# A change to a kernel

A Trainium2 kernel in raw Bass. Each change is traced through the code before it is run; then its result is given, and at the end why.

## The inputs

From the reference program:

~~~python
D_MODEL = 1024
BATCH = 1
SEQ = 1024
DEPTH = 1
NORM_EPS = 1e-6
GLA_HEADS = 4
GLA_DK = 64
GLA_DV = 128
GLA_GATE_RANK = 16
GLA_GATE_TEMP = 16.0
GLA_CHUNK = 64
GLA_KW = GLA_HEADS * GLA_DK
GLA_VW = GLA_HEADS * GLA_DV
HGRN_HEADS = 4
HGRN_DIM = 128
HGRN_CHUNK = 64
HGRN_W = HGRN_HEADS * HGRN_DIM
SSM_D_INNER = D_MODEL
SSM_HEAD_DIM = 64
SSM_HEADS = SSM_D_INNER // SSM_HEAD_DIM
SSM_GROUPS = 4
SSM_STATE = 128
SSM_CONV = 4
SSM_CHUNK = 128
SSM_CONV_DIM = SSM_D_INNER + 2 * SSM_GROUPS * SSM_STATE
N_BRANCHES = 3
MOE_GROUPS = 4
MOE_EXPERTS_PER_GROUP = 8
MOE_EXPERTS = MOE_GROUPS * MOE_EXPERTS_PER_GROUP
MOE_TOP_K = 2
MOE_FF = 512
MOE_BLOCK = 128
IN_SPLITS = (GLA_KW, GLA_KW, GLA_VW, GLA_GATE_RANK, GLA_VW,
             HGRN_W, HGRN_W, HGRN_W, HGRN_W,
             SSM_D_INNER, SSM_CONV_DIM, SSM_HEADS,
             N_BRANCHES * D_MODEL)
kernel_name = "hybrid_gla_hgrn2_ssd_hmoe"
~~~

The reference program's inputs, by name, type and shape:

~~~text
x: float32 [1, 1024, 1024]
norm1_w: float32 [1, 1024]
w_in: float32 [1, 1024, 9760]
gla_gk_up: float32 [1, 16, 256]
gla_gk_bias: float32 [1, 256]
gla_norm_w: float32 [1, 512]
hgrn_lb_logits: float32 [1, 512]
hgrn_norm_w: float32 [1, 512]
ssm_conv_w: float32 [1, 4, 2048]
ssm_conv_b: float32 [1, 2048]
ssm_dt_bias: float32 [1, 16]
ssm_a_log: float32 [1, 16]
ssm_d: float32 [1, 16]
ssm_norm_w: float32 [1, 1024]
w_br_gla: float32 [1, 512, 1024]
w_br_hgrn: float32 [1, 512, 1024]
w_br_ssm: float32 [1, 1024, 1024]
w_out: float32 [1, 1024, 1024]
norm2_w: float32 [1, 1024]
router_group_w: float32 [1, 1024, 4]
router_group_b: float32 [1, 4]
router_expert_w: float32 [1, 1024, 32]
router_expert_b: float32 [1, 32]
moe_w_gate: float32 [1, 32, 1024, 512]
moe_w_up: float32 [1, 32, 1024, 512]
moe_w_down: float32 [1, 32, 512, 1024]
final_norm_w: float32 [1024]
~~~

## The kernel

This version passes the check below. Parts that the changes do not touch are left out, as marked.

~~~python
import math
from contextlib import ExitStack
import numpy as np
import concourse.bass as bass
from concourse import mybir
F32 = mybir.dt.float32
F32R = mybir.dt.float32r
I32 = mybir.dt.int32
U32 = mybir.dt.uint32
U8 = mybir.dt.uint8
ALU = mybir.AluOpType
ACT = mybir.ActivationFunctionType
AX = mybir.AxisListType
P = 128
T = 1024
D = 1024
CH = 128
NCH = T // CH
KT = D // P
# ... lines 20 to 25 left out
N_EXPERTS, FF = 32, 512
# ... lines 27 to 31 left out
COL = {}
_at = 0
for _name, _w in WIDTHS.items():
    COL[_name] = _at
# ... lines 36 to 47 left out
    def sem(name):
        made.append(ctx.enter_context(nc.semaphore(name)))
        return made[-1]
# ... lines 51 to 53 left out
class Chain:
    def __init__(self, eng, sem):
        self.eng, self.sem, self.base, self.n = eng, sem, 0, 0
    def link(self, ins):
        self.n += 1
        ins.then_inc(self.sem, 1)
        self.eng.wait_ge(self.sem, self.base + self.n)
# ... lines 61 to 65 left out
def norm1_and_decays(nc, io, dr, ident, h_hi, h_lo, w_raw, w_hi, w_lo):
# ... lines 67 to 73 left out
    with ExitStack() as ctx:
        sb = lambda name, shape, dt=F32: ctx.enter_context(nc.sbuf_tensor(name, shape, dt))
        sem = semaphores(nc, ctx)
# ... lines 77 to 180 left out
        def _(pool):
            nc.gpsimd.memset(ident[:], 0.0).then_inc(ident0, 1)
# ... lines 183 to 192 left out
            nc.gpsimd.tensor_tensor(v_lo[:], v_raw[:], v_hi[:].bitcast(F32), ALU.subtract).then_inc(v_split, 1)
            for i in range(len(PAIRS)):
# ... lines 195 to 198 left out
                nc.gpsimd.tensor_copy(w_hi[b][:], w_raw[b][:]).then_inc(pool_own, 1)
                pool.wait_ge(pool_own, 3 + i)
                nc.gpsimd.tensor_tensor(w_lo[b][:], w_raw[b][:], w_hi[b][:].bitcast(F32), ALU.subtract).then_inc(w_split, 1)
        @block.scalar
        def _(act):
# ... lines 204 to 206 left out
            def upper_part(c):
                act.wait_ge(hf_ready, c + 1)
                nc.scalar.copy(h_hi[:, :, c * CH:(c + 1) * CH], h_f[c % 2][:]).then_inc(hi_ready, 1)
# ... lines 210 to 251 left out
        def _(dve):
# ... lines 253 to 255 left out
            def rest(c):
                dve.wait_ge(hi_ready, c + 1)
                nc.vector.tensor_tensor(h_lo[:, :, c * CH:(c + 1) * CH], h_f[c % 2][:],
                                        h_hi[:, :, c * CH:(c + 1) * CH].bitcast(F32), ALU.subtract).then_inc(h_ready, 1)
# ... lines 260 to 275 left out
            nc.vector.tensor_scalar(lb[:, 3, :], lb[:, 2, :], -1.0, 1.0, ALU.mult, ALU.add).then_inc(oml_ready, 1)
# ... lines 277 to 280 left out
            def to_abs(q):
# ... lines 282 to 285 left out
                if q == 0:
                    own.link(nc.vector.tensor_copy(glow[:], acc[0][0:GLA_RANK, :]))
                    r = slice(DT, DT + 16)
                    nc.vector.tensor_scalar(xs[b][r, :], acc[0][r, :], dt_bias[r, :], None, ALU.add).then_inc(acc_free, 1)
                    dve.wait_ge(acc_free, 1)
                else:
# ... lines 292 to 294 left out
                    else:
                        nc.vector.tensor_scalar(xs[b][:], acc[q % 3][:], gk_bias[:, q - HF_T - 1:q - HF_T], None,
                                                ALU.add).then_inc(acc_free, 1)
# ... lines 298 to 300 left out
            for q in range(N_CHAIN):
# ... lines 302 to 309 left out
                if q == 0:
# ... lines 311 to 313 left out
                    nc.vector.tensor_tensor_scan(cum[b][r, :], seg0[r, :], xs[b][r, :], 0.0, ALU.mult, ALU.add).then_inc(cum_ready, 1)
                    continue
                own.link(nc.vector.scalar_tensor_tensor(ld[b][:], xs[b][:], 0.0, ab[b][:], ALU.min, ALU.subtract))
                if q <= HF_T:
                    if q >= 3:
                        dve.wait_ge(keys_stored[b], 16 * ((q - 1) // 2))
                    nc.vector.tensor_tensor(keys[b][:], ld[b][:], xs[b][:], ALU.subtract).then_inc(karg_ready, 1)
# ... lines 321 to 323 left out
                nc.vector.tensor_tensor_scan(cum[b][:], seg0[:], ld[b][:], 0.0, ALU.mult, ALU.add).then_inc(cum_ready, 1)
        @block.tensor
        def _(pe):
# ... lines 327 to 346 left out
            def pair(i, q):
                pe.wait_ge(w_split, i + 1)
                for a in range(2):
# ... lines 350 to 353 left out
                    ws = slice(a * P, (a + 1) * P)
                    tile(q + a, w_hi[i % 2][:, :, ws], w_lo[i % 2][:, :, ws])
            for i in range(HF_T // 2):
                pair(i, 1 + 2 * i)
            for g in range(GK_T):
                q = 1 + HF_T + g
                pe.wait_ge(acc_free, q - 2)
                for half in range(2):
                    hs = slice(half * 512, half * 512 + 512)
                    ins = nc.tensor.matmul(acc[q % 3][:, hs], gk_up[:, g * P:(g + 1) * P], glow[:, hs], start=True, stop=True)
# ... lines 364 to 376 stand in the diff
    with ExitStack() as ctx:
        sb = lambda name, shape, dt=F32: ctx.enter_context(nc.sbuf_tensor(name, shape, dt))
        sem = semaphores(nc, ctx)
# ... lines 380 to 390 left out
        stored = [sem(f"stored{b}") for b in range(2)]
        pad_ready = sem("pad_ready")
# ... lines 393 to 398 stand in the diff
            for t, (col, kind, dram) in enumerate(HEAD):
                body(t, t % 2, 0, t // 2, col, kind, dram)
# ... lines 401 to 422 left out
        def _(pool):
            def body(t, b, j, turn, col, kind, dram):
# ... lines 425 to 429 left out
                pool.sem_inc(passed, 1)
                nc.gpsimd.tensor_copy(w_hi[b][:], w_raw[b][:]).then_inc(hi_ready, 1)
# ... lines 432 to 440 stand in the diff
                if kind == "conv":
                    nc.scalar.copy(u[b][:, :, PAD:PAD + T], ps[b][:].rearrange("p (a t) -> p a t", t=T)).then_inc(u_ready, 1)
# ... lines 443 to 445 left out
                if kind == "conv":
# ... lines 447 to 463 left out
        def _(dve):
# ... lines 465 to 470 left out
            with dve.Fori(0, pairs // 2) as i:
                own.turn(i, 2 * 2 * (SSM_CONV - 1))
                for b in range(2):
# ... lines 474 to 477 left out
                    for k in range(SSM_CONV):
                        for a in range(2):
# ... lines 480 to 484 left out
                            if k < SSM_CONV - 1:
                                own.link(ins) if a == 1 else ins.then_inc(own.sem, 1)
# ... lines 487 to 489 left out
        def _(pe):
            def body(t, b, j, turn, col, kind, dram):
# ... lines 492 to 494 left out
                hi, lo = w_hi[b], w_lo[b]
# ... lines 496 to 511 left out
            steps(pe, body)
LATE_T = WIDTHS["gates"] // P
# ... lines 514 to 520 stand in the diff
    NS = NL + 2
    CT = 6
    QT = 8
    NH = GLA_HEADS + HG_HEADS
    N_PAR = 5
    HALF = P // 2
    GH = SSM_HEADS // SSM_GROUPS
    LAST = NCH - 1
    with ExitStack() as ctx:
        sb = lambda name, shape, dt=F32: ctx.enter_context(nc.sbuf_tensor(name, shape, dt))
        sem = semaphores(nc, ctx)
        many = lambda n, name, shape, dt=F32: [sb(f"{name}{b}", shape, dt) for b in range(n)]
# ... lines 533 to 538 left out
        ex = many(3, "ex", [P, CT * CH])
        k_lv, q_lv = many(2, "k_lv", [P, CT * CH]), many(2, "q_lv", [P, QT * HALF])
        score = sb("score", [P, NH * CH])
        state = sb("state", [P, CT, P])
# ... lines 543 to 545 left out
        bT = sb("bT", [P, SSM_GROUPS, P])
        hst = sb("hst", [P, SSM_HEADS, SSM_HD])
# ... lines 548 to 555 stand in the diff
        mask_d = sb("mask_d", [P, 4 * CH], U8)
        tri = sb("tri", [P, CH])
        mean_a, mean_b = sb("mean_a", [P, P]), sb("mean_b", [P, P])
        eps = sb("eps", [P, 1])
        nw, nw_s, d_col = sb("nw", [P, NH]), sb("nw_s", [P, 8]), sb("d_col", [P, 8])
        psum = ctx.enter_context(nc.psum_tensor("psum", [P, 8, 512], F32))
# ... lines 562 to 568 stand in the diff
        qk_loaded = [sem(f"qk_loaded{b}") for b in range(2)]
        tok_loaded = sem("tok_loaded")
# ... lines 571 to 586 left out
        l_loaded = [sem(f"l_loaded{b}") for b in range(2)]
        l_hi_ready = sem("l_hi_ready")
        l_split = sem("l_split")
        l_done = sem("l_done")
        l_evicted = sem("l_evicted")
# ... lines 592 to 602 left out
        o_ready = sem("o_ready")
# ... lines 604 to 622 left out
        wdarg_ready = sem("wdarg_ready")
        small_ready = sem("small_ready")
# ... lines 625 to 630 stand in the diff
        sq2_ready = sem("sq2_ready")
        ms2_ready = sem("ms2_ready")
# ... lines 633 to 639 left out
        turns = lambda c: c // 2 + 1
        @block.sync
        def _(sp):
# ... lines 643 to 655 left out
            def load_bc(c):
                sp.dma_start(bc_in[:], tiles(dr["xbc"][1024:2048], c)).then_inc(bc_loaded, 16)
# ... lines 658 to 660 left out
            def load_x(c):
                sp.dma_start(x_in[:], tiles(dr["xbc"][0:1024], c)).then_inc(x_loaded, 16)
# ... lines 663 to 666 left out
            def load_eb(c):
                for a in range(2):
                    sp.dma_start(eb_in[a * HALF:(a + 1) * HALF, :, :],
                                 dr["b_ssm"][a::2, c * CH:(c + 1) * CH].unsqueeze(0).to_broadcast([HALF, 8, CH])).then_inc(eb_loaded, 16)
# ... lines 671 to 694 left out
            for c in range(NCH):
                n = c + 1
                if n < NCH:
                    sp.wait_ge(inter_ready, c + 1)
                    load_bc(n)
                    sp.wait_ge(inter_used, c + 1)
# ... lines 701 to 703 left out
                    sp.wait_ge(intra_ready, 2 * c + 2)
# ... lines 705 to 721 left out
        def _(pool):
# ... lines 723 to 725 left out
            for lv, h in enumerate(LEVELS):
                nb = CH // (2 * h)
                if lv:
                    pool.wait_ge(mask_ready, lv)
# ... lines 730 to 746 left out
            def dec(c, lv):
                i, at = NE * c + lv, b_in[c % 2]
                if lv == 0:
                    pool.wait_ge(b_loaded[c % 2], 16 * turns(c))
# ... lines 751 to 753 left out
                if lv < NL:
                    h = LEVELS[lv]
                    view = at[:].rearrange("p a (n w) -> p (a n) w", w=2 * h)
                    nc.gpsimd.tensor_tensor(out.rearrange("p (n w) -> p n w", w=2 * h), view,
                                            view[:, :, h - 1:h].to_broadcast([P, CT * CH // (2 * h), 2 * h]),
                                            ALU.subtract).then_inc(d_ready, 1)
                else:
                    nc.gpsimd.tensor_tensor(out.rearrange("p (a w) -> p a w", w=CH),
                                            at[:, :, CH - 1:CH].to_broadcast([P, CT, CH]), at[:], ALU.subtract).then_inc(d_ready, 1)
            def x_weighted(c):
                pool.wait_ge(small_ready, c + 1)
                pool.wait_ge(intra_ready, 2 * c + 2)
                nc.gpsimd.tensor_tensor(xdt[:], xdt[:], wd[c % 2][:, 1, :].unsqueeze(2).to_broadcast([P, SSM_HEADS, SSM_HD]),
                                        ALU.mult).then_inc(xw_ready, 1)
            for c in range(NCH):
                for lv in range(NE):
                    dec(c, lv)
                    if lv == 2 and c:
                        x_weighted(c - 1)
        @block.scalar
# ... lines 774 to 793 stand in the diff
                if h % 2 and t + 2 < LATE_T:
                    late_hi(t + 2)
                if h % 2 == 0 and h >= 2 and t + 3 < LATE_T:
                    late_load(t + 3)
            def relative(c, lv):
                i, h = NE * c + lv, LEVELS[lv]
                act.wait_ge(d_ready, i + 1)
                e = ex[i % 3][:].rearrange("p (n w) -> p n w", w=2 * h)
                nc.scalar.activation(e[:, :, 0:h], e[:, :, 0:h], ACT.Exp, scale=-1.0)
                nc.scalar.activation(e[:, :, h:2 * h], e[:, :, h:2 * h], ACT.Exp).then_inc(e_ready, 1)
# ... lines 804 to 808 left out
            def ssm_squares(c):
# ... lines 810 to 812 left out
                nc.scalar.activation(yb, yt[:], ACT.Square).then_inc(sq2_ready, 1)
            def ssm_scale(c):
                act.wait_ge(ms2_ready, c + 1)
                nc.scalar.activation(flat(rs2[:]), mid_ps[:, 0:512], ACT.Ln, bias=eps[:]).then_inc(ms2_read, 1)
                act.wait_ge(ms2_read, c + 1)
# ... lines 818 to 831 stand in the diff
                nc.scalar.activation(wd[b][:, 2, :], wmat[:, :, CH - 1], ACT.Exp)
                nc.scalar.activation(eb_in[:], eb_in[:], ACT.Exp).then_inc(small_ready, 1)
                def differences(heads):
# ... lines 835 to 852 stand in the diff
                nc.scalar.copy(flat(bT[:]), ssm_ps).then_inc(bT_ready, 1)
                i = NE * c + NL
# ... lines 855 to 858 left out
                nc.scalar.copy(flat(k_in[b][:]), mid_ps[:, 0:CT * P]).then_inc(kT_ready, 1)
                late(h0 + 3)
                act.wait_ge(o_ready, c + 1)
                if c:
                    act.wait_ge(ya_stored, 16 * c)
# ... lines 864 to 874 stand in the diff
            act.wait_ge(tok_ps_ready, 1)
            nc.scalar.copy(tok[:].rearrange("p c a h -> p (c a h)"), ssm_ps[:, 0:NCH * 2 * SSM_HEADS]).then_inc(tok_ready, 1)
            late(1)
            late(2)
# ... lines 879 to 884 stand in the diff
            gla_hgrn_scale(LAST)
            ssm_squares(LAST)
            for h in range(PREFIX + PER_CHUNK * NCH, LATE_H):
                late(h)
                if h == PREFIX + PER_CHUNK * NCH:
                    ssm_scale(LAST)
# ... lines 891 to 893 left out
        def _(dve):
            own = Chain(dve, dve_own)
# ... lines 896 to 902 stand in the diff
                    late_lo(h // 2 + 2)
            nc.vector.memset(eps[:], EPS).then_inc(eps_ready, 1)
            own.link(nc.vector.memset(state[:], 0.0))
            own.link(nc.vector.memset(hst[:], 0.0))
            own.link(nc.vector.memset(score[:], 0.0))
            for b in range(2):
                own.link(nc.vector.memset(k_lv[b][:], 0.0))
            for lv in range(NL):
# ... lines 911 to 931 stand in the diff
                dve.wait_ge(rs_ready, c + 1)
                tt(ya, o_ps.rearrange("p (k t) -> p k t", t=CH), ya, ALU.mult).then_inc(o_used, 1)
                dve.wait_ge(g_loaded, 32 * (c + 1))
                dve.wait_ge(o_used, c + 1)
                for h in range(NH):
                    ins = stt(ya[:, h, :], g_in[:, h, :], nw[:, h:h + 1], ya[:, h, :], ALU.mult, ALU.mult)
                ins.then_inc(ya_ready, 1)
            def ssm_state(c):
                dve.wait_ge(hupd_ready, c + 1)
                own.link(tt(hst[:], hst[:], wd[c % 2][:, 2, :].unsqueeze(2).to_broadcast([P, SSM_HEADS, SSM_HD]), ALU.mult))
                tt(hst[:], hst[:], o_ps.rearrange("p (h e) -> p h e", e=SSM_HD), ALU.add).then_inc(hst_ready, 1)
            def ssm_out(c):
                dve.wait_ge(rs2_ready, c + 1)
                for k in range(8):
                    ins = stt(yb[:, k, :], yt[:, k, :], nw_s[:, k:k + 1], rs2[:, k // 2, :], ALU.mult, ALU.mult)
                ins.then_inc(yb_ready, 1)
            def body(c):
                b, h0 = c % 2, PREFIX + PER_CHUNK * c
                def factors(lv):
                    h, e = LEVELS[lv], ex[(NE * c + lv) % 3]
                    dve.wait_ge(e_ready, NE * c + lv + 1)
                    v = lambda x: x.rearrange("p (n w) -> p n w", w=2 * h)
                    k6 = v(flat(k_in[b][:]))
                    q8 = q_in[b][:].rearrange("p a (n w) -> p a n w", w=2 * h)
                    e6 = e[:].rearrange("p (a n w) -> p a n w", a=CT, w=2 * h)
                    ql = q_lv[lv % 2][:].rearrange("p (a n h) -> p a n h", a=QT, h=h)
                    tt(v(k_lv[lv % 2][:])[:, :, 0:h], k6[:, :, 0:h], v(e[:])[:, :, 0:h], ALU.mult)
                    tt(ql[:, 0:2], q8[:, 0:2, :, h:2 * h], e6[:, 0:2, :, h:2 * h], ALU.mult)
                    tt(ql[:, 2:8], q8[:, 2:8, :, h:2 * h], e6[:, :, :, h:2 * h], ALU.mult).then_inc(qk_ready, 1)
                def diagonal_in(a):
                    n = NS * c + a
                    dve.wait_ge(sc_ready, n + 1)
                    if n:
                        dve.wait_ge(score_ready, n)
                    dve.sem_inc(passed, 1)
                    nc.vector.copy_predicated(score[:, a * 512:(a + 1) * 512], mask_d[:], sc_ps[a]).then_inc(score_ready, 1)
                def scores_in(lv):
                    n, h = NS * c + 2 + lv, LEVELS[lv]
                    dve.wait_ge(sc_ready, n + 1)
                    dve.wait_ge(score_ready, n)
                    dve.sem_inc(passed, 1)
                    v = lambda x: x.rearrange("p (n h) -> p n h", h=h)
                    nc.vector.copy_predicated(score[:].rearrange("p (n w) -> p n w", w=2 * h)[:, :, h:2 * h],
# ... lines 975 to 1017 stand in the diff
                dve.wait_ge(eb6_ready, c + 1)
                tt(q_in[b][:, 0:2, :], q_in[b][:, 0:2, :], b_in[b][:, 0:2, :], ALU.mult)
                tt(q_in[b][:, 2:8, :], q_in[b][:, 2:8, :], b_in[b][:], ALU.mult).then_inc(q_dec_ready, 1)
                scores_in(6)
# ... lines 1022 to 1025 left out
                late(h0 + 2)
                dve.wait_ge(small_ready, c + 1)
                dve.wait_ge(inter_ready, c + 1)
                tt(yt[:], inter_ps.rearrange("p (k t) -> p k t", t=CH), eb_in[:], ALU.mult).then_inc(inter_used, 1)
                late(h0 + 3)
# ... lines 1031 to 1045 stand in the diff
            ssm_out(LAST)
        @block.tensor
        def _(pe):
            at = [0]
            def fill(n):
                for _ in range(n):
# ... lines 1052 to 1063 stand in the diff
            SLOT = LATE_MM // 3
            def heads():
                for h in range(GLA_HEADS):
                    yield h, h // 2 + 2 * (h % 2), h // 2, slice(HALF * (h % 2), HALF * (h % 2) + HALF)
                for h in range(HG_HEADS):
                    yield GLA_HEADS + h, 4 + h, 2 + h, slice(0, P)
# ... lines 1070 to 1078 stand in the diff
                pe.wait_ge(qk_loaded[b], 80 * turns(c))
                if c:
                    pe.wait_ge(inter_used, c)
                for half in range(2):
                    for h, qa, a, r in heads():
                        if h // 4 == half:
                            ins = nc.tensor.matmul(sc_ps[half][:, (h % 4) * CH:(h % 4 + 1) * CH], k_in[b][:, a, :], q_in[b][:, qa, :],
# ... lines 1086 to 1100 left out
            def intra(c, s):
                if s == 0:
                    pe.wait_ge(w_ready, c + 1)
                    pe.wait_ge(bT_ready, c + 1)
                else:
                    pe.wait_ge(intra_used, 2 * c + 1)
                for h in range(s * 8, s * 8 + 8):
                    r = slice(HALF * (h % 2), HALF * (h % 2) + HALF)
                    k = h // 2 - 4 * s
                    ins = nc.tensor.matmul(ssm_ps[r, k * CH:(k + 1) * CH], xdt[:, h, :], wmat[:, h, :], start=True, stop=True,
                                           skip_group_check=True)
                ins.then_inc(intra_ready, 1)
# ... lines 1113 to 1118 stand in the diff
                level(c, 1)
                fill(SLOT)
                level(c, 2)
                pe.wait_ge(bc_loaded, 16 * (c + 1))
                if c:
                    pe.wait_ge(intra_used, 2 * c)
# ... lines 1125 to 1169 left out
                ins.then_inc(o_ready, 1)
# ... lines 1171 to 1181 left out
                intra(c, 0)
# ... lines 1183 to 1185 left out
                for half in range(2):
                    ins = nc.tensor.matmul(mid_ps[:, half * 512:(half + 1) * 512], mean_a[:], flat(ya)[:, half * 512:(half + 1) * 512],
# ... lines 1188 to 1194 stand in the diff
            for c in range(NCH):
                ins = nc.tensor.transpose(ssm_ps[:, c * 2 * SSM_HEADS:(c + 1) * 2 * SSM_HEADS], staged[0:2 * SSM_HEADS, c * CH:(c + 1) * CH],
                                          ident[0:2 * SSM_HEADS, 0:2 * SSM_HEADS])
            ins.then_inc(tok_ps_ready, 1)
            fill((PREFIX - 1) * LATE_MM)
            pe.wait_ge(eps_ready, 1)
            pe.wait_ge(dve_own, 5)
# ... lines 1202 to 1207 stand in the diff
                fill(1)
def merge(nc, io, dr, m_hi, m_lo):
    HT = T // 2
    YK = 16
    BRANCH = ((0, 4), (4, 8), (8, 16))
    DM = D // P
    PIECES, PK = 8, YK // 8
    NY = 4
    LINKS = 5
    with ExitStack() as ctx:
        sb = lambda name, shape, dt=F32: ctx.enter_context(nc.sbuf_tensor(name, shape, dt))
        sem = semaphores(nc, ctx)
# ... lines 1220 to 1222 left out
        w_raw = [sb(f"wb_raw{b}", [P, YK, P]) for b in range(2)]
        w_hi = [sb(f"wb_hi{b}", [P, YK, P], F32R) for b in range(2)]
        w_lo = [sb(f"wb_lo{b}", [P, YK, P], F32R) for b in range(2)]
# ... lines 1226 to 1247 left out
        def _(sp):
            def body(n, b, half, d, turn):
                sp.wait_ge(w_ready, n + TWO - 1)
                col = bass.ds(d * P, P)
                for name, (k0, k1) in zip(("w_br_gla", "w_br_hgrn", "w_br_ssm"), BRANCH):
                    sp.dma_start(w_raw[b][:, k0:k1, :], io[name][:, col].rearrange("(k p) n -> p k n", p=P)).then_inc(w_loaded[b], 16)
# ... lines 1254 to 1266 left out
        def _(act):
            nc.scalar.preload_act_table(ACT.Sigmoid)
            def split(n, b, turn):
                act.wait_ge(w_loaded[b], 48 * turn + 48)
                act.wait_ge(mm_done, n + TWO - 1)
                nc.scalar.copy(w_hi[b][:], w_raw[b][:]).then_inc(w_hi_ready, 1)
# ... lines 1273 to 1275 left out
            with act.Fori(0, 2) as half:
                split(DM * half, 0, (DM // 2) * half)
                act.wait_ge(mm_done, DM * half + TWO)
                for p in range(PIECES):
                    act.wait_ge(y_loaded[p % NY], 16 * (PIECES // NY) * half + 16 * (p // NY + 1))
                    nc.scalar.copy(y_hi[:, p * PK:(p + 1) * PK, :], y_raw[p % NY][:]).then_inc(y_hi_ready, 1)
# ... lines 1282 to 1292 left out
        def _(dve):
# ... lines 1294 to 1296 left out
            def before(half):
                dve.wait_ge(mm_done, DM * half + TWO)
                for p in range(PIECES):
                    dve.wait_ge(y_hi_ready, PIECES * half + (p + 1))
                    ks = slice(p * PK, (p + 1) * PK)
                    nc.vector.tensor_tensor(y_lo[:, ks, :], y_raw[p % NY][:], y_hi[:, ks, :].bitcast(F32), ALU.subtract).then_inc(y_ready, 1)
            def split(n, b):
                dve.wait_ge(w_hi_ready, n + 1)
                nc.vector.tensor_tensor(w_lo[b][:], w_raw[b][:], w_hi[b][:].bitcast(F32), ALU.subtract).then_inc(w_ready, 1)
# ... lines 1306 to 1352 left out
def output_and_route(nc, io, dr, ident, m_hi, m_lo, w_raw, gate_raw):
    NL = N_GROUPS + N_EXPERTS
    BIG = 3e38
    with ExitStack() as ctx:
        sb = lambda name, shape, dt=F32: ctx.enter_context(nc.sbuf_tensor(name, shape, dt))
        sem = semaphores(nc, ctx)
        w_hi = sb("wo_hi", [P, KT, D], F32R)
        w_lo = sb("wo_lo", [P, KT, D], F32R)
# ... lines 1361 to 1431 left out
        def _(sp):
# ... lines 1433 to 1444 left out
            for c in range(NCH):
                if c == NCH // 2:
                    for p in range(AHEAD):
                        sp.dma_start(gate_raw[p][:], piece(io, 0, p)).then_inc(pieces_in, 16)
                    for p in range(DN):
                        sp.dma_start(w_raw[p][:], piece(io, 0, GU + p)).then_inc(pieces_in, 16)
# ... lines 1451 to 1499 left out
        def _(act):
            own = Chain(act, act_own)
            nc.scalar.preload_act_table_set(EXP_LN_SET)
            for p in range(KT // 2):
                act.wait_ge(w_loaded[p % 2], 16 * (p // 2 + 1))
                nc.scalar.copy(w_hi[:, 2 * p:2 * p + 2, :], w_raw[p % 2][:]).then_inc(w_hi_ready, 1)
            act.wait_ge(const_ready, N_CONST)
            for c in range(NCH):
# ... lines 1508 to 1517 left out
                nc.scalar.copy(h2T[:].rearrange("p k t -> p (k t)"), t_ps[:]).then_inc(hT_sb, 1)
# ... lines 1519 to 1523 left out
        def _(dve):
# ... lines 1525 to 1527 left out
            for p in range(KT // 2):
                dve.wait_ge(w_hi_ready, p + 1)
                tt(w_lo[:, 2 * p:2 * p + 2, :], w_raw[p % 2][:], w_hi[:, 2 * p:2 * p + 2, :].bitcast(F32), ALU.subtract).then_inc(w_ready, 1)
            dve.wait_ge(par_in, 16 * 5)
            dve.wait_ge(const_ready, N_CONST)
            def logits_in(c):
                dve.wait_ge(lg_ready, c + 1)
                tt(lg[:, c, :], l_ps[:, 0:NL], rb[:], ALU.add).then_inc(lg_in, 1)
            for c in range(NCH):
# ... lines 1537 to 1541 left out
                tt(x2[b][:], o_ps[b][:], x_in[b][:], ALU.add).then_inc(x2_ready, 1)
# ... lines 1543 to 1655 left out
def experts_first_slabs(nc, io, dr, ident, dn_raw, gate_raw, x2_kept):
    LAST = N_EXPERTS - 1
    FK = FF // P
    with ExitStack() as ctx:
        sb = lambda name, shape, dt=F32: ctx.enter_context(nc.sbuf_tensor(name, shape, dt))
        sem = semaphores(nc, ctx)
        many = lambda n, name, shape, dt=F32: [sb(f"{name}{b}", shape, dt) for b in range(n)]
# ... lines 1663 to 1769 left out
        def _(act):
            nc.scalar.preload_act_table(ACT.Silu)
            act.wait_ge(recs_in, 16)
            def gate_up(e, p):
                act.wait_ge(gu_in[p], 16 * e + 16)
                wait_past(act, gu_used, GU * e + (p + 1 - GU))
                nc.scalar.copy(gu_hi[p][:], gu_raw[p][:]).then_inc(gu_hi_ready, 1)
            def down(e, p):
# ... lines 1778 to 1783 left out
                raw, hi, _ = down_buffers(e, p)
                nc.scalar.copy(hi, raw).then_inc(dn_hi_ready, 1)
# ... lines 1786 to 1789 left out
            def rows(e, b):
                act.wait_ge(xT_ready, e + 1)
                wait_past(act, gu_used, GU * e - GU)
                nc.scalar.copy(xT_hi[b][:].rearrange("p k t -> p (k t)"), xT_ps[:]).then_inc(xT_hi_ready, 1)
            def body(e, b, turn):
# ... lines 1795 to 1810 left out
                nc.scalar.copy(hT_hi[:].rearrange("p k t -> p (k t)"), hT_ps[:]).then_inc(hT_hi_ready, 1)
# ... lines 1812 to 1817 left out
        def _(dve):
            def gate_up(e, p):
                dve.wait_ge(gu_hi_ready, GU * e + (p + 1))
                nc.vector.tensor_tensor(gu_lo[p][:], gu_raw[p][:], gu_hi[p][:].bitcast(F32), ALU.subtract).then_inc(gu_ready, 1)
            def down(e, p):
                dve.wait_ge(dn_hi_ready, DN * e + (p + 1))
                raw, hi, lo = down_buffers(e, p)
                nc.vector.tensor_tensor(lo, raw, hi.bitcast(F32), ALU.subtract).then_inc(dn_ready, 1)
            def rows(e, b):
                dve.wait_ge(xT_hi_ready, e + 1)
                nc.vector.tensor_tensor(xT_lo[b][:].rearrange("p k t -> p (k t)"), xT_ps[:],
                                        xT_hi[b][:].rearrange("p k t -> p (k t)").bitcast(F32), ALU.subtract).then_inc(xT_split, 1)
            def body(e, b, turn):
# ... lines 1831 to 1843 left out
                nc.vector.tensor_tensor(hT_lo[:].rearrange("p k t -> p (k t)"), hT_ps[:],
                                        hT_hi[:].rearrange("p k t -> p (k t)").bitcast(F32), ALU.subtract).then_inc(hT_split, 1)
# ... lines 1846 to 1850 left out
        def _(pe):
# ... lines 1852 to 1857 left out
            def down(e):
                pe.wait_ge(hT_split, e + 1)
                wait_past(pe, y_ready, e)
                for p in range(DN):
                    pe.wait_ge(dn_ready, DN * e + (p + 1))
                    _, hi, lo = down_buffers(e, p)
# ... lines 1864 to 1897 left out
def experts_further_slabs(nc, io, dr, ident):
    FK = FF // P
    with ExitStack() as ctx:
        sb = lambda name, shape, dt=F32: ctx.enter_context(nc.sbuf_tensor(name, shape, dt))
        sem = semaphores(nc, ctx)
# ... lines 1903 to 1972 left out
        def _(act):
            nc.scalar.preload_act_table(ACT.Silu)
            def body(n, place, expert):
                act.wait_ge(xT_ready, n + 1)
                nc.scalar.copy(xT[:].rearrange("p k t -> p (k t)"), xT_ps[:]).then_inc(xT_sb, 1)
# ... lines 1978 to 1980 left out
                nc.scalar.copy(hT[:].rearrange("p k t -> p (k t)"), hT_ps[:]).then_inc(hT_sb, 1)
# ... lines 1982 to 2014 left out
def finish(nc, io, dr, out, x2_kept):
    with ExitStack() as ctx:
        sb = lambda name, shape, dt=F32: ctx.enter_context(nc.sbuf_tensor(name, shape, dt))
        sem = semaphores(nc, ctx)
# ... lines 2019 to 2046 left out
        def _(dve):
# ... lines 2048 to 2050 left out
            def add(c):
# ... lines 2052 to 2055 left out
                nc.vector.tensor_tensor(rows[b][:, 0, :], x2, rows[b][:, 1, :], ALU.add).then_inc(sum_ready, 1)
# ... lines 2057 to 2079 left out
def build(nc, io, out):
    dr = {name: nc.dram_tensor(f"s_{name}", shape, dt).ap() for name, shape, dt in (
        ("qk", [512, T], F32),
        ("silu_a", [1024, T], F32),
        ("silu_b", [1536, T], F32),
        ("v", [T, 1024], F32),
        ("xbc", [2048, T], F32),
# ... lines 2087 to 2093 left out
        ("work", [16, 2], I32),
        ("pairs", [2 * T, D], F32))}
# ... lines 2096 to 2108 stand in the diff
        many = lambda n, name, shape: [ctx.enter_context(nc.sbuf_tensor(f"{name}{b}", shape, F32, side="right")) for b in range(n)]
        dn_raw, gate_raw = many(DN, "dn_raw", [P, DK, D]), many(AHEAD, "gate_raw", [P, GK, FF])
        output_and_route(nc, io, dr, ident, m_hi, m_lo, dn_raw, gate_raw)
        merged_parts.close()
        x2_kept = many(KEPT, "x2_kept", [P, D])
        experts_first_slabs(nc, io, dr, ident, dn_raw, gate_raw, x2_kept)
        experts_further_slabs(nc, io, dr, ident)
# ... lines 2116 to 2132 left out
    io = {name: nc.dram_tensor(name, a.shape, mybir.dt.from_np(a.dtype), kind="ExternalInput").ap() for name, a in layer.items()}
# ... lines 2134 to 2137 left out
~~~

## The check

Each version is built for the chip and then run in the instruction-level simulator with its race detector on. The run must end, and the outputs must be finite and agree with the reference within bounds. A version can fail by a data race, a semaphore race, a deadlock, NaN or inf, wrong values, a read of memory that it has not written, or a refusal by the build. The simulator fills memory that was never written with NaN and refuses most reads of bytes that still belong to an earlier tile.

## Change 1, to the kernel above

~~~diff
--- before.py
+++ after.py
@@ -364,13 +364,13 @@
                 ins.then_inc(mm_done, 1)
             for i in range(QK_T // 2):
                 pair(HF_T // 2 + i, N_CHAIN + 2 * i)
-def project(nc, io, dr, h_hi, h_lo, w_raw, w_hi, w_lo):
+def project(nc, io, dr, h_hi, h_lo, w_raw, w_hi, w_lo, l_raw, l_hi, l_lo):
     HEAD = [(FIRST_PAIR, "silu", dr["silu_a"][0:PAIR]), (FIRST_PAIR + PAIR, "silu", dr["silu_a"][PAIR:2 * PAIR])]
     LOOPS = [(COL["hq"], 2, "silu", dr["silu_a"][512:1024]),
              (COL["hg"], 6, "silu", dr["silu_b"]),
+             (COL["sxbc"], 8, "conv", dr["xbc"]),
              (COL["gv"], 2, "tokens", dr["v"][:, 0:512]),
-             (COL["hi"], 2, "tokens", dr["v"][:, 512:1024]),
-             (COL["sxbc"], 8, "conv", dr["xbc"])]
+             (COL["hi"], 2, "tokens", dr["v"][:, 512:1024])]
     PAD = SSM_CONV - 1
     TAPS = SSM_CONV + 1
     N_STEPS = len(HEAD) + sum(n for _, n, _, _ in LOOPS)
@@ -393,6 +393,8 @@
         u_ready = sem("u_ready")
         conv_ready = sem("conv_ready")
         passed = sem("passed")
+        late_loaded = sem("late_loaded")
+        late_hi_ready = sem("late_hi_ready")
         dve_own = sem("dve_own")
         block = ctx.enter_context(nc.Block())
         def steps(eng, body):
@@ -432,9 +434,16 @@
                 pool.wait_ge(hi_ready, t)
                 nc.gpsimd.tensor_tensor(w_lo[b][:], w_raw[b][:], w_hi[b][:].bitcast(F32), ALU.subtract).then_inc(split_ready, 1)
             steps(pool, body)
+            pool.wait_ge(late_loaded, 32)
+            for b in range(2):
+                nc.gpsimd.tensor_copy(l_hi[b][:], l_raw[b][:]).then_inc(late_hi_ready, 1)
+                pool.wait_ge(late_hi_ready, b + 1)
+                nc.gpsimd.tensor_tensor(l_lo[b][:], l_raw[b][:], l_hi[b][:].bitcast(F32), ALU.subtract)
         @block.scalar
         def _(act):
             nc.scalar.preload_act_table(ACT.Silu)
+            for b in range(2):
+                act.dma_start(l_raw[b][:], io["w_gates"][b].rearrange("p (k n) -> p k n", k=KT)).then_inc(late_loaded, 16)
             act.wait_ge(pad_ready, 1)
             def body(t, b, j, turn, col, kind, dram):
                 act.wait_ge(mm_done, t + 1)
@@ -514,7 +523,13 @@
 LATE_H = 2 * LATE_T
 LATE_MM = 3 * KT
 PREFIX, PER_CHUNK = 5, 5
-def mixers(nc, io, dr, ident, h_hi, h_lo):
+def late_bank(h):
+    if h < PREFIX:
+        return 7 if h % 2 == 0 else 5
+    if h > PREFIX + PER_CHUNK * NCH:
+        return 7 if (h - PREFIX - PER_CHUNK * NCH) % 2 == 0 else 0
+    return 7
+def mixers(nc, io, dr, ident, h_hi, h_lo, l_raw, l_hi, l_lo):
     LEVELS = [64 >> n for n in range(7)]
     NL = len(LEVELS)
     NE = NL + 1
@@ -548,8 +563,6 @@
         yt = sb("yt", [P, 8, CH])
         wd = many(2, "wd", [P, 3, SSM_HEADS])
         rs2 = sb("rs2", [P, SSM_GROUPS, CH])
-        l_raw = many(2, "l_raw", [P, KT, P])
-        l_hi, l_lo = many(2, "l_hi", [P, KT, P], F32R), many(2, "l_lo", [P, KT, P], F32R)
         l_out = many(2, "l_out", [P, 512])
         mask_f = sb("mask_f", [P, HALF])
         mask = many(NL, "mask", [P, NH * HALF], U8)
@@ -562,7 +575,7 @@
         two = lambda n: psum[:, n:n + 2, :].rearrange("p a b -> p (a b)")
         sc_ps = [psum[:, 0, :], psum[:, 1, :]]
         inter_ps, mid_ps, o_ps = two(0), two(2), two(4)
-        ssm_ps, late_ps = psum[:, 6, :], psum[:, 7, :]
+        ssm_ps = psum[:, 6, :]
         ya, yb = y_out[:, 0:NH, :], y_out[:, NH:2 * NH, :]
         flat = lambda ap: ap.rearrange("p k t -> p (k t)")
         b_loaded = [sem(f"b_loaded{b}") for b in range(2)]
@@ -625,6 +638,7 @@
         xw_ready = sem("xw_ready")
         intra_ready = sem("intra_ready")
         intra_used = sem("intra_used")
+        xd_ready = sem("xd_ready")
         inter_ready = sem("inter_ready")
         inter_used = sem("inter_used")
         yt_ready = sem("yt_ready")
@@ -774,20 +788,19 @@
         def _(act):
             nc.scalar.preload_act_table_set(EXP_LN_SET)
             def late_load(t):
-                if t >= 2:
-                    act.wait_ge(l_split, t - 1)
+                if t >= 4:
+                    act.wait_ge(l_split, t - 3)
                 act.dma_start(l_raw[t % 2][:], io["w_gates"][t].rearrange("p (k n) -> p k n", k=KT)).then_inc(l_loaded[t % 2], 16)
             def late_hi(t):
-                act.wait_ge(l_loaded[t % 2], 16 * turns(t))
-                if t >= 2:
-                    act.wait_ge(l_done, 2 * (t - 2) + 2)
+                act.wait_ge(l_loaded[t % 2], 16 * (t // 2))
+                act.wait_ge(l_done, 2 * (t - 2) + 2)
                 nc.scalar.copy(l_hi[t % 2][:], l_raw[t % 2][:]).then_inc(l_hi_ready, 1)
             def late(h):
                 t = h // 2
                 act.wait_ge(l_done, h + 1)
                 if h >= 2:
                     act.wait_ge(l_stored[h % 2], 16 * (h // 2))
-                nc.scalar.copy(l_out[h % 2][:], late_ps).then_inc(l_evicted, 1)
+                nc.scalar.copy(l_out[h % 2][:], psum[:, late_bank(h), :]).then_inc(l_evicted, 1)
                 act.wait_ge(l_evicted, h + 1)
                 act.dma_start(dr["gates"][t * P:(t + 1) * P, (h % 2) * 512:(h % 2) * 512 + 512], l_out[h % 2][:])\
                     .then_inc(l_stored[h % 2], 16)
@@ -818,14 +831,13 @@
                 nc.scalar.activation(rs2[:], rs2[:], ACT.Exp, scale=-0.5).then_inc(rs2_ready, 1)
             def body(c):
                 b, h0 = c % 2, PREFIX + PER_CHUNK * c
-                relative(c, 1)
                 if c:
                     gla_hgrn_scale(c - 1)
                 relative(c, 2)
+                relative(c, 3)
+                late(h0)
                 if c:
                     ssm_squares(c - 1)
-                late(h0)
-                relative(c, 3)
                 act.wait_ge(wdarg_ready, c + 1)
                 act.wait_ge(eb_loaded, 32 * (c + 1))
                 nc.scalar.activation(wd[b][:, 1, :], wd[b][:, 0, :], ACT.Exp)
@@ -835,18 +847,18 @@
                     for h in heads:
                         nc.scalar.activation(wmat[:, h, :], wmat[:, h, :], ACT.Relu, scale=-1.0, bias=tok[:, c, 0, h:h + 1])\
                             .then_inc(seg_ready, 1)
+                relative(c, 4)
                 act.wait_ge(small_ready, c + 1)
                 differences(range(SSM_HEADS // 2))
-                relative(c, 4)
                 late(h0 + 1)
+                relative(c, 5)
                 if c:
                     ssm_scale(c - 1)
                 differences(range(SSM_HEADS // 2, SSM_HEADS))
-                relative(c, 5)
+                relative(c, 6)
+                late(h0 + 2)
                 act.wait_ge(seg_ready, SSM_HEADS * (c + 1))
                 nc.scalar.activation(wmat[:], wmat[:], ACT.Exp, scale=-1.0).then_inc(wexp_ready, 1)
-                relative(c, 6)
-                late(h0 + 2)
                 act.wait_ge(bT_ps_ready, c + 1)
                 if c:
                     act.wait_ge(hupd_ready, c)
@@ -864,11 +876,8 @@
                 nc.scalar.activation(flat(ya), o_ps, ACT.Square).then_inc(sq_ready, 1)
                 if c < LAST:
                     relative(c + 1, 0)
+                    relative(c + 1, 1)
                 late(h0 + 4)
-            late_load(0)
-            late_load(1)
-            late_hi(0)
-            late_hi(1)
             late_load(2)
             late_load(3)
             late(0)
@@ -879,6 +888,7 @@
             act.wait_ge(eps_ready, 1)
             relative(0, 0)
             late(3)
+            relative(0, 1)
             late(4)
             for c in range(NCH):
                 body(c)
@@ -896,7 +906,7 @@
             tt = nc.vector.tensor_tensor
             stt = nc.vector.scalar_tensor_tensor
             def late_lo(t):
-                dve.wait_ge(l_hi_ready, t + 1)
+                dve.wait_ge(l_hi_ready, t - 1)
                 tt(l_lo[t % 2][:], l_raw[t % 2][:], l_hi[t % 2][:].bitcast(F32), ALU.subtract).then_inc(l_split, 1)
             def late(h):
                 if h % 2 and h // 2 + 2 < LATE_T:
@@ -911,21 +921,21 @@
                 dve.wait_ge(mask_sem, 3 * lv + 3)
                 nc.vector.tensor_copy(mask[lv][:].rearrange("p (a h) -> p a h", h=HALF),
                                       mask_f[:].unsqueeze(1).to_broadcast([P, NH, HALF])).then_inc(mask_ready, 1)
-                if lv == 1:
-                    late_lo(0)
-                if lv == 3:
-                    late_lo(1)
             dve.wait_ge(mask_ready, NL)
             own.link(nc.vector.tensor_copy(mask_d[:].rearrange("p (a h) -> p a h", h=CH),
                                            ident[:].unsqueeze(1).to_broadcast([P, 4, CH])))
             dve.wait_ge(const_ready, 3)
-            def ssm_sum(c):
-                dve.wait_ge(intra_ready, 2 * c + 2)
-                tt(yt[:, 4:8, :], ssm_ps.rearrange("p (k t) -> p k t", t=CH), yt[:, 4:8, :], ALU.add).then_inc(intra_used, 1)
+            def intra_in(c, s):
+                dve.wait_ge(intra_ready, 2 * c + s + 1)
+                ks = slice(4 * s, 4 * s + 4)
+                tt(yt[:, ks, :], ssm_ps.rearrange("p (k t) -> p k t", t=CH), yt[:, ks, :], ALU.add).then_inc(intra_used, 1)
+            def x_in_sum(c):
                 dve.wait_ge(intra_used, 2 * c + 2)
                 for k in range(8):
                     ins = stt(yt[:, k, :], x_in[:, k, :], d_col[:, k:k + 1], yt[:, k, :], ALU.mult, ALU.add)
-                own.link(ins)
+                ins.then_inc(xd_ready, 1)
+            def z_gated(c):
+                dve.wait_ge(xd_ready, c + 1)
                 dve.wait_ge(z_loaded, 16 * (c + 1))
                 tt(yt[:], yt[:], z_in[:], ALU.mult).then_inc(yt_ready, 1)
             def gla_hgrn_out(c):
@@ -975,43 +985,47 @@
                                               v(mask[lv][:]), v(sc_ps[lv % 2])).then_inc(score_ready, 1)
                 dve.wait_ge(qk_loaded[b], 80 * turns(c))
                 factors(0)
+                factors(1)
                 if c:
-                    ssm_sum(c - 1)
+                    dve.wait_ge(o_ready, c)
+                diagonal_in(0)
+                diagonal_in(1)
+                if c:
+                    gla_hgrn_out(c - 1)
+                    intra_in(c - 1, 1)
                     late(h0 - 1)
-                    dve.wait_ge(o_ready, c)
                 else:
                     late(3)
-                diagonal_in(0)
-                diagonal_in(1)
-                factors(1)
                 scores_in(0)
+                factors(2)
                 if c:
-                    gla_hgrn_out(c - 1)
+                    x_in_sum(c - 1)
+                scores_in(1)
+                factors(3)
+                if c:
+                    z_gated(c - 1)
                 dve.wait_ge(bb_loaded, 16 * (c + 1))
                 dve.wait_ge(tok_ready, 1)
                 tt(wd[b][:, 0, :], wmat[:, :, CH - 1], tok[:, c, 0, :], ALU.subtract).then_inc(wdarg_ready, 1)
-                factors(2)
-                scores_in(1)
-                factors(3)
                 scores_in(2)
-                late(h0)
+                factors(4)
                 dve.wait_ge(cb_ready, c + 1)
                 tt(cbm[:], ssm_ps.rearrange("p (g t) -> p g t", t=CH), tri[:].unsqueeze(1).to_broadcast([P, SSM_GROUPS, CH]), ALU.mult)\
                     .then_inc(cbm_ready, 1)
                 if c:
                     ssm_state(c - 1)
-                factors(4)
                 scores_in(3)
+                factors(5)
+                late(h0)
                 late(h0 + 1)
-                factors(5)
                 scores_in(4)
-                if c:
-                    ssm_out(c - 1)
+                factors(6)
                 dve.wait_ge(xT_ready, c + 1)
                 tt(xdt[:], mid_ps.rearrange("p (h e) -> p h e", e=SSM_HD),
                    tok[:, c, 1, :].unsqueeze(2).to_broadcast([P, SSM_HEADS, SSM_HD]), ALU.mult).then_inc(xdt_ready, 1)
-                factors(6)
                 scores_in(5)
+                if c:
+                    ssm_out(c - 1)
                 dve.wait_ge(e_ready, NE * c + NE)
                 dve.wait_ge(qk_ready, NE * c + NL)
                 tt(k_in[b][:], k_in[b][:], ex[(NE * c + NL) % 3][:].rearrange("p (a t) -> p a t", t=CH), ALU.mult).then_inc(qk_ready, 1)
@@ -1031,15 +1045,16 @@
                 dve.wait_ge(upd_ready, c + 1)
                 own.link(tt(state[:], state[:], b_in[b][:, :, CH - 1:CH].to_broadcast([P, CT, P]), ALU.mult))
                 tt(state[:], state[:], mid_ps[:, 0:CT * P].rearrange("p (a e) -> p a e", e=P), ALU.add).then_inc(state_ready, 1)
-                dve.wait_ge(intra_ready, 2 * c + 1)
                 dve.wait_ge(inter_used, c + 1)
-                tt(yt[:, 0:4, :], ssm_ps.rearrange("p (k t) -> p k t", t=CH), yt[:, 0:4, :], ALU.add).then_inc(intra_used, 1)
+                intra_in(c, 0)
             late(1)
             for c in range(NCH):
                 if c == 1:
                     dve.wait_ge(par_in, 16 * N_PAR)
                 body(c)
-            ssm_sum(LAST)
+            intra_in(LAST, 1)
+            x_in_sum(LAST)
+            z_gated(LAST)
             gla_hgrn_out(LAST)
             for h in range(PREFIX + PER_CHUNK * NCH - 1, LATE_H):
                 late(h)
@@ -1052,12 +1067,17 @@
                     h, i = divmod(at[0], LATE_MM)
                     at[0] += 1
                     t, half, k, q = h // 2, h % 2, i // 3, i % 3
+                    bank = late_bank(h)
                     if i == 0:
-                        pe.wait_ge(l_split, t + 1)
-                        if h:
-                            pe.wait_ge(l_evicted, h)
+                        if t >= 2:
+                            pe.wait_ge(l_split, t - 1)
+                        before = [g for g in range(h) if late_bank(g) == bank]
+                        if before:
+                            pe.wait_ge(l_evicted, before[-1] + 1)
+                        if bank == 0:
+                            pe.wait_ge(inter_used, NCH)
                     w, x = ((l_hi, h_hi), (l_hi, h_lo), (l_lo, h_hi))[q]
-                    ins = nc.tensor.matmul(late_ps, w[t % 2][:, k, :], x[:, k, half * 512:half * 512 + 512],
+                    ins = nc.tensor.matmul(psum[:, bank, :], w[t % 2][:, k, :], x[:, k, half * 512:half * 512 + 512],
                                            start=i == 0, stop=i == LATE_MM - 1, skip_group_check=True)
                     if i == LATE_MM - 1:
                         ins.then_inc(l_done, 1)
@@ -1070,9 +1090,11 @@
             def level(c, lv):
                 pe.wait_ge(qk_ready, NE * c + lv + 1)
                 pe.wait_ge(score_ready, NS * c + lv + 1)
-                for h, qa, a, r in heads():
-                    ins = nc.tensor.matmul(sc_ps[lv % 2][:, h * HALF:(h + 1) * HALF], k_lv[lv % 2][:, a * CH:(a + 1) * CH],
-                                           q_lv[lv % 2][:, qa * HALF:(qa + 1) * HALF], start=True, stop=True)
+                ql = q_lv[lv % 2][:].rearrange("p (a n) -> p a n", n=HALF)
+                for a in range(CT):
+                    n, q2 = (2 * a, ql[:, a:4:2, :]) if a < 2 else (a + 2, ql[:, a + 2:a + 3, :])
+                    ins = nc.tensor.matmul(sc_ps[lv % 2][:, n * HALF:(n + q2.shape[1]) * HALF], k_lv[lv % 2][:, a * CH:(a + 1) * CH],
+                                           q2, start=True, stop=True)
                 ins.then_inc(sc_ready, 1)
             def diagonal(c):
                 b = c % 2
@@ -1113,6 +1135,8 @@
             def body(c):
                 b = c % 2
                 diagonal(c)
+                if c:
+                    intra(c - 1, 1)
                 fill(SLOT)
                 level(c, 0)
                 fill(SLOT)
@@ -1188,7 +1212,6 @@
                                            start=True, stop=True)
                 ins.then_inc(ms_ready, 1)
                 fill(SLOT)
-                intra(c, 1)
             fill(LATE_MM)
             pe.wait_ge(tok_loaded, 32)
             staged = flat(yt[:])
@@ -1202,6 +1225,7 @@
             pe.wait_ge(const_ready, 3)
             for c in range(NCH):
                 body(c)
+            intra(LAST, 1)
             fill(LATE_MM)
             ssm_means(LAST)
             while at[0] < LATE_H * LATE_MM:
@@ -2096,13 +2120,16 @@
     with ExitStack() as ctx:
         ctx.enter_context(nc.allow_non_contiguous_dma(reason="small parameters, one element for a partition"))
         ident = ctx.enter_context(nc.sbuf_tensor("ident", [P, P], F32))
-        with nc.sbuf_tensor("h_hi", [P, KT, T], F32R) as h_hi, nc.sbuf_tensor("h_lo", [P, KT, T], F32R) as h_lo:
+        with ExitStack() as front:
+            h_hi, h_lo = (front.enter_context(nc.sbuf_tensor(n, [P, KT, T], F32R)) for n in ("h_hi", "h_lo"))
             with ExitStack() as pairs:
                 two = lambda name, dt: [pairs.enter_context(nc.sbuf_tensor(f"{name}{b}", [P, KT, PAIR], dt)) for b in range(2)]
                 w_parts = two("w_raw", F32), two("w_hi", F32R), two("w_lo", F32R)
                 norm1_and_decays(nc, io, dr, ident, h_hi, h_lo, *w_parts)
-                project(nc, io, dr, h_hi, h_lo, *w_parts)
-            mixers(nc, io, dr, ident, h_hi, h_lo)
+                late_parts = [[front.enter_context(nc.sbuf_tensor(f"{n}{b}", [P, KT, P], dt, side="right")) for b in range(2)]
+                              for n, dt in (("l_raw", F32), ("l_hi", F32R), ("l_lo", F32R))]
+                project(nc, io, dr, h_hi, h_lo, *w_parts, *late_parts)
+            mixers(nc, io, dr, ident, h_hi, h_lo, *late_parts)
         merged_parts = ExitStack()
         m_hi, m_lo = (merged_parts.enter_context(nc.sbuf_tensor(n, [P, KT, T], F32R)) for n in ("m_hi", "m_lo"))
         merge(nc, io, dr, m_hi, m_lo)
~~~

### Trace

1. Hunks in order.
 - `project` takes `l_raw, l_hi, l_lo`, and its `LOOPS` run conv before the two token loops.
 - Two semaphores are added: `late_loaded`, `late_hi_ready`.
 - Pool splits late tiles 0 and 1 at its end; ACT issues their loads first.
 - `late_bank` puts late halves in banks 7, 5 or 0. `mixers` drops its own `l_raw`, `l_hi`, `l_lo` buffers and `late_ps`.
 - `xd_ready` is added. `late_load`, `late_hi`, `late_lo` and the PE wait are renumbered.
 - ACT body: `relative`, `late` and the `wmat` Exp move.
 - DVE: `ssm_sum` splits into `intra_in`, `x_in_sum`, `z_gated`; `factors(1)` runs ahead of the diagonals, and later `factors` keep their place among the `scores_in` but move ahead of other work.
 - PE: `fill` picks a bank, `level` issues six matmuls, and `intra(c, 1)` moves past the next `diagonal`.
 - `build` allocates `late_parts` on the right side.

2. Who writes the late tiles first? ACT DMAs `l_raw[0..1]`; Pool waits `late_loaded` 32, the full total of both DMAs. The Trainium skill warns that partial DMA counts prove nothing; a total of all issued increments does not have that defect. Pool waits `late_hi_ready, b + 1` before each subtract. The last `l_lo[1]` subtract carries no increment, so its visibility in `mixers` rests on the end of the block, whose lines are not printed. GpSimd touches SBUF only, which is legal.

3. Renumbering. Tiles 0 and 1 no longer count. `late_lo(2)` brings `l_split` to 1, `late_lo(3)` to 2.
 - `late_load(4)` overwrites tile 2's raw bytes and waits `l_split` 1; `late_load(23)` waits 20, which is tile 21.
 - `late_hi(2)` waits `l_loaded[0]` 16 and `l_done` 2; `late_hi(3)` waits `l_loaded[1]` 16 and `l_done` 4; `late_hi(4)` waits 32 and 6.
 - `late_lo(t)` waits `l_hi_ready` t-1, and PE waits `l_split` t-1 for t at least 2. All counts agree.

4. Banks. LATE_T is 24, LATE_H 48. Halves 0 to 4 use 7,5,7,5,7; 5 to 45 use 7; 46 uses 0; 47 uses 7. Does bank 5 meet `o_ps` (banks 4 and 5)? Body 0's first fill starts half 5 and waits `l_evicted` 5, so half 3 was evicted before any `o_ps` matmul in PE order. Half 3 itself waits `l_evicted` 2. Half 46 waits `inter_used, NCH`, the last read of banks 0 and 1. Half 47 waits `l_evicted` 46. No bank is shared while in use.

5. Prologue deadlock? ACT `late(2)` calls `late_load(4)`, needing `late_lo(2)`: DVE `late(1)` before the loop, fed by `late_hi(2)` in ACT `late(1)`. ACT `late(4)` calls `late_load(5)`, needing `l_split` 2, which comes from DVE `late(3)` after both diagonals and after `factors(1)`. `factors(1)` needs `relative(0, 1)`, placed before `late(4)`. The diagonals need PE past half 4, which needs `l_split` 1 and `l_evicted` 3. The chain ends.

6. Buffer reuse by early factors. `factors(2)` rewrites `k_lv[0]` after `scores_in(0)`, whose `sc_ready` wait covers level 0. `factors(3)` follows `scores_in(1)`, and so on to `factors(6)` after `scores_in(4)`. Next chunk, `factors(0)` and `factors(1)` follow `scores_in(6)` and `scores_in(5)`. The score tile is rewritten only after `o_ready, c`, which now stands before `diagonal_in(0)`. Closed.

7. Merged `level` matmuls. Heads 0..3 have (qa, a) = (0,0),(2,0),(1,1),(3,1). For a=0, `ql[:, 0:4:2]` gives 0 and 2 at columns 0..127; for a=1, 1 and 3 at 128..255. For a=2..5, n = qa = 4..7. Output placement equals the old one; each output is at most 128 columns in one bank. The moving operand is `[P, 2, 64]` with 128 elements and partition dim first.

8. Moved `intra(c, 1)`. It reads `xdt` and `wmat` after `diagonal(c+1)`. Pool's `x_weighted` waits `intra_ready` 2c+2, and SP prints `sp.wait_ge(intra_ready, 2 * c + 2)` in the refill sequence, so both overwriters named there stay behind it. It waits `intra_used` 2c+1, and the next `cb` waits `intra_used` 2(c+1), so bank 6 stays ordered. Could SP block the next diagonal's load? `qk_loaded` has two buffers, but the lines that load them are left out.

9. DVE sums. `intra_in(c, 0)` and `(c, 1)` give `intra_used` 2c+1 and 2c+2; `x_in_sum` waits 2c+2; `z_gated` waits `xd_ready` c+1. The read-after-write waits the skill asks for on one Vector queue are present. `dve_own` 5 still counts state, hst, score and two `k_lv`.

10. ACT's cycle risk: the `wmat` Exp now follows `late(h0 + 2)`, which needs PE nine slots into the body. PE's `intra(c, 0)` waits `w_ready`, but also `bT_ready`, whose copy already stood after `late(h0 + 2)`. The ninth slot therefore already preceded it. `relative(c, 3)` now precedes `late(h0)`; Pool's dec 3 follows `x_weighted(c-1)`, released by `intra(c-1, 1)` before the first fill. `factors(6)` needs `relative(6)`, which needs `ssm_scale(c-1)` but not `xdt`. No cycle appears.

11. Conv before tokens in `project`: the conv copy increments `u_ready`. Whether PSUM and store waits count uniformly over t lies in lines left out (443-445, 492-494), so nothing decides it. Space: `late_parts` add 6 × 4 KiB = 24 KiB to `project` beside 64 KiB of h and 48 KiB of weights; the rest is not printed.

12. `ssm_out(c-1)` moves after `scores_in(5)`; it still precedes the write of `yt` from `inter_ps`, and `rs2_ready` implies ACT has read `yt`. Closed.

13. No printed line yields a fault. The riskiest new access is late half 3 in bank 5 beside `o_ps`, closed by `pe.wait_ge(l_evicted, before[-1] + 1)` for half 5. Remaining doubt is the reordered `LOOPS` with hidden counts, where a hang would be the likeliest failure. The forecast is a pass.

Verdict before the run: it passes the check (chance of passing: 73 in 100).

### Result

The version deadlocked.

~~~text
DeadlockException: Deadlock detected!
simulate(): machine quiescent with 12 timeline(s) still parked — deadlock:
  Core 0: DVE waits for ACT, ACT waits for DVE.
  The program has branches, so an instruction said to be still to come may never run.
  Core 0: DVE is stuck at I-4511 (TensorTensor, kernel.py:968): e_ready (Sem189) is 5 and must be >= 6. ACT I-3626 (Activation, kernel.py:816) would add 1, but comes 2 instructions after I-3623, where ACT is stuck; 58 more instructions would add to it.
  Core 0: ACT is stuck at I-3623 (DMACopy, kernel.py:793): l_split (Sem183) is 2 and must be >= 3. DVE I-4515 (TensorTensor, kernel.py:910) would add 1, but comes 3 instructions after I-4511, where DVE is stuck; 19 more instructions would add to it.
  Core 0: SP is stuck at I-3162 (DMACopy, kernel.py:671): inter_ready (Sem224) is 0 and must be >= 1. PE I-5905 (Matmult, kernel.py:1197) would a
~~~

## Trying a fix

In chunk 0, `h0` is 5. DVE is in `factors(5)`: its `e_ready` wait is 0 + 5 + 1 = 6, supplied by ACT's `relative(c, 5)`. ACT stands before that, in `late(h0 + 1)`, which is `late(6)`: it calls `late_load(6)` and needs `l_split` 3. The third increment is `late_lo(4)`, made by DVE's `late(5)`, which is `late(h0)`. The change moved `late(h0)` behind `factors(5)`, so each engine waits for the other; SP's line is cut. In general ACT's `late(h)` for even `h` from 2 to 40 needs DVE's `late(h - 1)`, so every even chunk repeats this. The repair must put `late(h0)` ahead of `factors(5)`. Directly after `factors(4)` it adds no new wait, because ACT runs `late(h0)` before `relative(c, 4)`, and no later `scores_in` can hold it. Pairs reaching `late(h0 - 1)` and `late(h0 + 1)` to `late(h0 + 3)` are ordered.

~~~diff
--- before.py
+++ after.py
@@ -1010,4 +1010,5 @@
                 scores_in(2)
                 factors(4)
+                late(h0)
                 dve.wait_ge(cb_ready, c + 1)
                 tt(cbm[:], ssm_ps.rearrange("p (g t) -> p g t", t=CH), tri[:].unsqueeze(1).to_broadcast([P, SSM_GROUPS, CH]), ALU.mult)\
@@ -1017,5 +1018,4 @@
                 scores_in(3)
                 factors(5)
-                late(h0)
                 late(h0 + 1)
                 scores_in(4)
~~~

DVE now brings `l_split` to 3 before it waits for `e_ready` 6, so ACT can finish `late(6)` and reach `relative(c, 5)`. The order of the `late_lo` calls and all counts stay as they were, and no space is added. The first fault stopped chunk 0, so later faults may be hidden: the moved `intra(c, 1)` against left-out SP loads, or reuse of `x_in` and `wmat` after the sums were split. Those lines are not all printed, but the printed waits agree, so a pass is likelier. Chance of passing: 77 in 100.

The patched version passed the check.

The run confirms that the cycle is gone and that the printed and left-out waits of the reordered sums and of `intra(c, 1)` complete in the simulator; the patched version was not run on a chip. It cures the fault: the order of the `late_lo` calls stays, and no wait is added. It gives up only the place of `late(h0)` behind `factors(5)`. The "must" of the try was too strong: placing ACT's `late(h0 + 1)` behind `relative(c, 5)` would also break this cycle, but that was not run. The run does not test the change's other hunks one by one.

## Why change 1 failed

The deciding rule is that an increment helps a blocked engine only if the engine that makes it can reach it without something queued behind that block. The rule follows from each engine running its own instructions in order; the order is fixed in both queues, so no timing avoids the cycle.

Before the change, DVE called `late(h0)` after `scores_in(2)` and ahead of both `factors(4)` and `factors(5)`, so the split that ACT's next load needs never waited for `relative(c, 5)`.

A chip would be harmed too: the Trainium skill's "Debugging Trainium Hangs" names unsatisfiable semaphore waits as a cause of hangs (not run on a chip).

The trace in hindsight. Step 10 failed: "No cycle appears." It followed PE's slots and the `wmat` Exp, but never set ACT's `late(h0 + 1)` against the place of DVE's `late(h0)`. Step 5 applied exactly this test, `late_load` against `late_lo`, but only to the prologue halves. Step 3 checked the new counts of `l_split` and `late_load` correctly; counts that agree do not show that the increment is queued before the point where its engine blocks.

The printed lines showed it. In ACT's body `late(h0 + 1)` stands before `relative(c, 5)`, as it did in the passing kernel; in DVE's body the diff takes `late(h0)` from before `factors(4)` to after `factors(5)`. Step 13's "No printed line yields a fault." was false for the same reason, and it placed the likeliest hang in the reordered `LOOPS`, which the message does not name and which the patched version keeps.

To carry over. When a change moves a wait or an increment within one engine's queue, trace the first trip and one full steady trip with real indices, for each parity of the trip where the indices depend on it. Check that every increment a blocked instruction needs is queued on the other engine ahead of any wait that only an instruction behind the blocked one can release, directly or through a third engine. A wait that the blocked engine's earlier instructions satisfy does no harm.
